# A change to a kernel

A Trainium2 kernel in Tile. Each change is traced through the code before it is run; then its result is given, and at the end why.

## The inputs

From the reference program:

~~~python
D_MODEL = 1024
BATCH = 1
SEQ = 256
DEPTH = 1
GRID_W = 64
CTX_LEN = 256
EPS = 1e-6
ROPE_THETA = 10000.0
Q_BLOCK = 128
DIFF_HEADS = 4
DIFF_HEAD_DIM = 64
DIFF_V_DIM = 2 * DIFF_HEAD_DIM
DIFF_WIDTH = DIFF_HEADS * DIFF_V_DIM
DIFF_SCALE = DIFF_HEAD_DIM ** -0.5
MLA_HEADS = 4
MLA_NOPE = 128
MLA_ROPE = 64
MLA_V = 128
MLA_Q_RANK = 256
MLA_KV_RANK = 128
MLA_WIDTH = MLA_HEADS * MLA_V
MLA_SCALE = (MLA_NOPE + MLA_ROPE) ** -0.5
MIX_WIDTH = DIFF_WIDTH + MLA_WIDTH
ROPE_PAIRS = DIFF_HEAD_DIM // 4
IN_SPLITS = (DIFF_HEADS * 2 * DIFF_HEAD_DIM,
             DIFF_HEADS * 2 * DIFF_HEAD_DIM,
             DIFF_HEADS * DIFF_V_DIM,
             MLA_Q_RANK,
             MLA_KV_RANK,
             MLA_ROPE)
IN_COLS = sum(IN_SPLITS)
N_EXPERTS = 32
TOP_K = 4
D_FF = 1024
SWIGLU_LIMIT = 7.0
SWIGLU_ALPHA = 1.702
MOE_BLOCK = 128
POOL_WINDOWS = (2, 4, 8, 16)
POOL_GROUP = D_MODEL // 8
POOL_WIDTH = len(POOL_WINDOWS) * POOL_GROUP
DIL_HEADS_PER_GROUP = 4
S5_CH = 16
def setup_inputs(seed=0):
    out = dict(first_inputs(seed))
    for name, value in second_inputs(seed + 1).items():
        if name != "x":
            out[name + "_2"] = value
    return out
def setup_inputs(seed=0):
    import zlib
    import numpy as np
    out = dict(_drawn_inputs(seed))
    spreads = {}
    factors = {'attn_norm_w': 3.099,
     'q_norm_w': 8.0,
     'kv_norm_w': 8.0,
     'lambda_q1': 3.338,
     'lambda_q2': 200.0,
     'lambda_k2': 3.135,
     'subln_w': 3.532,
     'router_b': 10.663,
     'b1': 8.0,
     'b2': 8.0,
     'attn_norm_g_2': 4.152,
     'pool_scale_2': 6.681,
     's5_a_re_2': 64.0,
     's5_a_im_2': 31.4,
     's5_log_dt_2': 33.096,
     's5_b_re_2': 43.752,
     's5_b_im_2': 44.896,
     's5_c_re_2': 44.16,
     's5_c_im_2': 43.416,
     'ffn_norm_g_2': 13.331,
     'final_norm_g_2': 22.829,
     'rel_bias_2': 3.505}
    for name, (base, spread) in spreads.items():
        noise = np.random.default_rng([zlib.crc32(name.encode()), seed]).standard_normal(out[name].shape)
        drawn = base * np.exp(spread * noise) if base else spread * noise
        out[name] = jnp.asarray(drawn.astype(out[name].dtype))
    for name, factor in factors.items():
        out[name] = (out[name] * factor).astype(out[name].dtype)
    return out
~~~

## The kernel

This version passes the check below. Parts that the changes do not touch are left out, as marked.

~~~python
import math
from contextlib import ExitStack
import numpy as np
import concourse.bass as bass
import concourse.tile as tile
from concourse import mybir
F32 = mybir.dt.float32
F32R = mybir.dt.float32r
BF16 = mybir.dt.bfloat16
I32 = mybir.dt.int32
U32 = mybir.dt.uint32
AF = mybir.ActivationFunctionType
OP = mybir.AluOpType
AX = mybir.AxisListType
PSUM = bass.MemoryType.PSUM
DRAM = bass.MemoryType.DRAM
D = 1024
KB = 8
T = 256
EPS = 1e-6
LAM_INIT = 0.8 - 0.6 * math.exp(0.0)
N_EXP = 32
N_EARLY = 2
LAST = "GLGGBGBBB"
ADA = {8: (4,)}, (5, 6, 7, 8), (9, 10, 11)
MORE = ("q", "k0", "k1", "r", "b2", "b0", "b1", "v0", "v1")
# ... lines 27 to 36 stand in the diff
HID2 = 2816
SUB = 1024
C_ID, C_SEL, C_PERM, C_COS, C_SIN, C_PRE, C_P, C_SUF, C_NEG, C_MUL, C_IOTA, C_M4, C_M2, C_G2, C_BACK, C_INV, C_END = (
    int(z) for z in np.cumsum([0, 128, 2, 128, 256, 256, 128, 2, 128, 128, 128, 256, 4, 2, 2, 128, 1024]))
def shape_constants():
    f = np.float32
    c = np.zeros((128, C_END), f)
    i = np.arange(128)
    c[:, C_ID:C_SEL] = np.eye(128, dtype=f)
    c[:, C_SEL:C_PERM] = (i % 32)[:, None] == np.arange(2)[None, :]
    pos = i % 32
    partner = np.where(pos < 16, i + 16, i - 16)
    sign = np.where(pos < 16, -1.0, 1.0).astype(f)
    c[partner, C_PERM + i] = sign
    tok = np.arange(256)
    inv = (f(10000.0) ** (-np.arange(16, dtype=f) / f(16))).astype(f)
    axis = (i % 64) // 32
    place = np.where(axis[:, None] == 0, (tok // 64)[None, :], (tok % 64)[None, :]).astype(f)
    ang = (place * inv[i % 16][:, None]).astype(f)
    c[:, C_COS:C_SIN] = np.cos(ang)
    c[:, C_SIN:C_PRE] = np.sin(ang) * np.where(i % 32 < 16, f(-1.0), f(1.0))[:, None]
    c[:, C_PRE:C_P] = (i[:, None] < i[None, :]).astype(f)
    c[:, C_P:C_SUF] = i[:, None] + np.array([[0, 128]])
    c[:, C_SUF:C_NEG] = -(i[:, None] >= i[None, :]).astype(f)
    c[:, C_NEG:C_MUL] = np.where(i[:, None] < i[None, :], 0.0, -1e30).astype(f)
    c[:, C_MUL:C_IOTA] = (i[:, None] < i[None, :]).astype(f)
    c[:, C_IOTA:C_M4] = tok[None, :]
    c[:, C_M4:C_M2] = (i // 32)[:, None] == np.arange(4)[None, :]
    c[:, C_M2:C_G2] = (i // 64)[:, None] == np.arange(2)[None, :]
    c[:, C_G2:C_BACK] = (i // 16 % 2)[:, None] == np.arange(2)[None, :]
    c[:, C_BACK:C_INV] = np.eye(128, dtype=f)[::-1]
    for g, w in enumerate((2, 4, 8, 16)):
        c[:, C_INV + g * 256:C_INV + g * 256 + 256] = f(1.0) / np.minimum(tok + 1, w).astype(f)[None, :]
    j = np.arange(384)
    dist = 255 - j
    dd = np.clip(dist, 0, None)
    df = np.maximum(dd, 1).astype(f)
    large = 16 + (np.log(df / f(16)) / f(math.log(2048 / 16)) * f(16)).astype(np.int32)
    bucket = np.where(dd < 16, dd, np.minimum(large, 31))
    hot = np.zeros((32, 384), f)
    hot[bucket, j] = 1.0
    mask = np.zeros((12, 384), f)
    for h in range(12):
        ok = dist >= 0
        if h < 4:
            ok = ok & (dist <= 128)
        else:
            ok = ok & (dist % (4 if h < 8 else 16) == 0)
        mask[h] = np.where(ok, 0.0, -1e30)
    return c, hot, mask
class Chunk:
    def __init__(self, pieces, nk, nc_, more=False):
        self.pieces, self.nk, self.nc, self.more = pieces, nk, nc_, more
        self.tile, self.left = None, 0
class Place:
    def __init__(self, make, more=False, once=False):
        self.make, self.more, self.once, self.chunk = make, more, once, None
class Ring:
    def __init__(self, parts):
        self.parts = parts
    def __call__(self):
        self.parts = self.parts[1:] + self.parts[:1]
        return self.parts[-1]
class Stream:
    def __init__(self, K, raw, plan, look):
        self.K, self.look = K, look
        self.plan, self.item = iter(plan), None
        self.ahead, self.ready, self.last = [], [], None
        self.raws = [Place(lambda dt=F32: raw.tile([128, 2 * SUB], dt, name="raw", tag="raw")) for _ in range(4)]
        self.split, self.apart, self.kept, self.held = None, [], [], []
        self.use([])
    def use(self, others, first=True):
        self.places = others + self.raws if first else self.raws + others
    def add(self, others):
        self.places = others + self.places
    def load(self, n=99):
        nc = self.K.nc
        for _ in range(n):
            item = self.item or next(self.plan, None)
            self.item = item
# ... lines 117 to 132 left out
            while item is not None and item[0] is ch:
# ... lines 134 to 169 left out
    def get(self, hold=False):
# ... lines 171 to 173 left out
        while len(self.ready) < self.look + 1 and self.emit():
# ... lines 175 to 187 left out
    def free(self):
        while self.kept:
# ... lines 190 to 205 left out
class Kern:
# ... lines 207 to 270 left out
    def run(self, upto=9):
        tc, nc = self.tc, self.nc
        with ExitStack() as st:
            self.const = st.enter_context(tc.tile_pool(name="const", bufs=1, reuse_waits="tile"))
            self.keep = st.enter_context(tc.tile_pool(name="keep", bufs=2, reuse_waits="tile"))
# ... lines 276 to 279 left out
            with tc.tile_pool(name="early", bufs=1, side="right", reuse_waits="tile") as self.early, \
                    tc.tile_pool(name="big", bufs=1, side="right", reuse_waits="tile") as self.big:
# ... lines 282 to 288 left out
    def weights(self, upto):
# ... lines 290 to 292 left out
        if upto > 2:
            while not self.past:
# ... lines 295 to 378 left out
    def block1(self):
        tc, nc, A = self.tc, self.nc, self.A
        with ExitStack() as st:
# ... lines 382 to 386 left out
            self.xaT = self.keep.tile([128, KB, T], F32, name="xaT", tag="xT")
# ... lines 388 to 398 left out
            def drain(gens):
                gens = list(gens)
                while gens:
# ... lines 402 to 533 left out
    def prep_x(self):
# ... lines 535 to 538 left out
        self.xT = self.keep.tile([128, KB, T], F32, name="xT", tag="xT")
# ... lines 540 to 936 left out
    def moe(self):
        tc = self.tc
        with ExitStack() as st:
# ... lines 940 to 946 left out
            with tc.tile_pool(name="ps2a", bufs=1, space=PSUM, side="right", reuse_waits="tile") as pt:
# ... lines 948 to 951 left out
    def plan_moe(self):
        self.order = [0, 1] + [None] * (N_EXP - 2)
        for g in GROUPS:
            for p in g:
                while self.order[p] is None:
# ... lines 957 to 1008 left out
    def order_experts(self, ps, wa):
# ... lines 1010 to 1092 left out
        if SLIM < N_EXP:
            nc.vector.memset(self.room[:, SLIM:], 32.0)
# ... lines 1095 to 1152 left out
    def hidden_start(self, h, pick, n, q0=0):
# ... lines 1154 to 1158 left out
        else:
            sel = [pick[:, q0 + i:q0 + i + 1].to_broadcast([128, 128]) for i in range(len(h))]
# ... lines 1161 to 1163 left out
    def hidden_add(self, out, x, w, last, q0=0):
        w = w.rearrange("p (g q f) -> p g q f", g=2, q=4)
        for q, p in enumerate(out):
            self.nc.tensor.matmul(p, x, w[:, :, q0 + q, :], start=False, stop=last, skip_group_check=True)
    def turn_act(self, ps, v, at, q0, n):
# ... lines 1169 to 1174 left out
        nc.vector.tensor_copy(at[:, 2 * q0:2 * q0 + 2 * m, :].rearrange("p (a i) s -> p i a s", a=m),
                              p.rearrange("p i (a s) -> p i a s", a=m))
    def out_banks(self, ps, n):
        py = [ps.tile([128, 512 if n > 32 else 256], F32, name="py", tag="m", bufs=2) for _ in range(2 if n == 128 else 1)]
# ... lines 1179 to 1196 left out
                ys.append([y])
            else:
                y = self.m.tile([128, 2, 512], F32R, name="yw", tag="P", bufs=2) if o == 0 else None
                ys.append([y[:, i, :] for i in range(2)] if o == 0 else
                          [self.m.tile([128, 512], F32R, name="yh", tag=f"yh{i}", bufs=1) for i in range(2)])
                hi, lo, p, g = *ys[-1], py[o], inf[:, 0:1]
            self.marks = (nc.scalar.activation(hi, p, AF.Copy, scale=g),
                          nc.vector.scalar_tensor_tensor(out=lo, in0=p, scalar=g, in1=hi.bitcast(F32), op0=OP.mult,
                                                         op1=OP.subtract))
        return ys
    def combine(self, acc, ys, back, n):
        kw = dict(start=False, stop=False, skip_group_check=True)
        if n == 32:
            for j in range(2):
                for y in ys:
                    for a in range(4):
                        r = slice(32 * a, 32 * a + 32)
                        self.nc.tensor.matmul(acc[:, 2 * a + j, :], y[r, j * 128:j * 128 + 128], back[r, :], **kw)
            return
        for b in range(KB):
            cs = slice(b % 4 * 128, b % 4 * 128 + 128)
            for y in ys[b // 4]:
                self.nc.tensor.matmul(acc[:, b, :], y[:, cs], back, **kw)
    def slots(self, ranks, n, place):
        P = self.m.tile([128, 2, len(ranks), 128], F32, name="P", tag="P", bufs=2)
        src = self.iotas[n]
        for i, rank in enumerate(ranks):
            for t in range(2):
                self.mark = self.nc.vector.tensor_scalar(out=P[:, t, i, :], in0=src, scalar1=rank[:, t, :], scalar2=None,
                                                         op0=OP.is_equal).ins
        return P, Place(lambda: self.place(f"b{3 + place}", [128, len(ranks), KB, n], F32))
    def experts(self, S, ps, pa, wa, first):
        tc, nc, A, wk = self.tc, self.nc, self.A, self.m
        groups = GROUPS
        size = [128 if g[0] in WIDE else 32 if g[0] >= SLIM else 64 for g in groups]
        seq = [q for g in groups for q in g]
        P, xe = {}, {}
        tasks = []
        def later(subs, fn, *args):
            tasks.append([subs, fn, args])
        aside, beat = iter(()), 0
        def tick():
            nonlocal beat
            beat += 1
            for t in list(tasks):
                t[0] -= 1
                if t[0] <= 0:
                    tasks.remove(t)
                    t[1](*t[2])
            if beat % 2 == 0:
                next(aside, None)
        def know(j):
            if j < len(seq):
                z = seq[j]
                self.order[z] = nc.values_load(self.which[:, z:z + 1], engines=(mybir.EngineType.SP,),
                                               min_val=0, max_val=N_EXP - 1)
        xe[0] = first
        order = self.order_experts(ps, self.wa)
        with tc.issue_after(self.mark.ins):
            self.hidden_bias(self.biases[0])
        self.acc = acc = pa.tile([128, KB, T], F32, name="acc")
        def biases():
            for b in range(KB):
                nc.tensor.matmul(acc[:, b, :], self.biases[1][:, b * 128:(b + 1) * 128], self.GT, start=(b % 2 == 0), stop=False,
                                 skip_group_check=True)
        j = 0
        for g, places in enumerate(groups):
            more = g + 1 < len(groups)
            n = size[g]
            nb = next(z for z in (4, 2) if z * len(groups[g + 1]) * size[g + 1] <= 512) if more else 0
            todo = list(range(0, KB, nb)) if more else []
            for i, q in enumerate(places):
                if j:
                    know(j + 2)
                if i == 0 and g == 2:
                    with tc.issue_after(self.mark):
                        self.load_mix()
                if i == 0 and g == 4:
                    aside = self.mix_first(ps)
                x = xe[g][:, i]
# ... lines 1277 to 1287 stand in the diff
                    self.hidden_start(h, pick, n, q0)
                    for k in range(KB):
                        if q0 == 0:
                            ws.append(S.get(n == 128))
                        self.hidden_add(out, x[:, k, :], ws[k][:, 0, :], k == KB - 1, q0)
                        if q0:
                            S.release()
                        tick()
                        if j == 0:
                            if next(order, "end") == "end":
                                order = iter((0,) * 99)
                                wa.close()
                                know(2)
                            continue
                        if q0 == 0 and k == 2:
                            inf, back = self.slot_info(ps, P[g][:, :, i, :], lambda t: self.GI[:, t, q, :])
                            if i == 0 and more:
                                P[g + 1], xe[g + 1] = self.slots([self.rank[:, :, z:z + 1] for z in groups[g + 1]],
                                                                 size[g + 1], (g + 1) % 2)
                        elif q0 or k > 3:
                            if n == 128 or k % 2:
# ... lines 1309 to 1315 stand in the diff
                        else:
                            self.turn_act(ps, v, at, y, n)
                if j == 0:
                    P[0], _ = self.slots([self.rank[:, :, z:z + 1] for z in groups[0]], 64, 0)
                    inf, back = self.slot_info(ps, P[g][:, :, i, :], lambda t: self.GI[:, t, q, :])
                    P[1], xe[1] = self.slots([self.rank[:, :, z:z + 1] for z in groups[1]], size[1], 1)
                    biases()
                    S.add([Place(lambda: self.place("c", [128, 2 * SUB], F32))])
                py, out = self.out_banks(ps, n)
                for s in range(4):
                    w = S.get()
                    for k in range(2):
                        kk = 2 * s + k
                        self.out_add(out, at[:, kk, :], w[:, k, :], kk)
                    tick()
                later(2, self.combine, acc, self.scaled(py, inf, n), back, n)
                j += 1
        while tasks:
            tick()
        for _ in aside:
            pass
        self.past = True
        S.use([])
        S.load(1)
        with self.after(self.marks):
            S.set_apart(2)
        self.overflow(ps)
    def overflow(self, ps):
        tc, nc, wk = self.tc, self.nc, self.m
        most = nc.values_load(self.most, min_val=0, max_val=T)
        with tc.If(most > 0):
            nc.vector.memset(self.turn_no, 0.0)
            with tc.For_i(0, 2 * N_EXP, 1) as _:
                one = wk.tile([128, N_EXP], F32, name="one", tag="sg", bufs=2)
                low = wk.tile([128, N_EXP], F32, name="one2", tag="sg", bufs=2)
                nc.vector.tensor_scalar(out=one, in0=self.place2, scalar1=self.turn_no, scalar2=None, op0=OP.is_equal)
                nc.vector.tensor_scalar(out=low, in0=self.place2, scalar1=1.0, scalar2=self.turn_no, op0=OP.add, op1=OP.is_equal)
                f = wk.tile([128, 16], F32, name="ovf", tag="ovf")
                junk = wk.tile([128, N_EXP], F32, name="junk", tag="v", bufs=2)
                def take(src, out):
                    nc.vector.scalar_tensor_tensor(out=junk[:src.shape[0]], in0=src, scalar=1.0, in1=one[:src.shape[0]],
                                                   op0=OP.mult, op1=OP.mult, accum_out=out)
                nc.vector.tensor_reduce(out=f[:, 0:1], in_=low, axis=AX.X, op=OP.add)
                nc.vector.tensor_tensor(out=one, in0=one, in1=low, op=OP.add)
                take(self.which_f, f[0:1, 1:2])
                take(self.over_f, f[0:1, 2:3])
                nc.vector.scalar_tensor_tensor(out=f[0:1, 3:4], in0=f[0:1, 0:1], scalar=-128.0, in1=f[0:1, 2:3],
                                               op0=OP.mult, op1=OP.add)
                nc.vector.tensor_scalar(out=f[0:1, 3:4], in0=f[0:1, 3:4], scalar1=0.0, scalar2=None, op0=OP.max)
                ints = wk.tile([1, 2], I32, name="ints", tag="ints")
                nc.vector.tensor_copy(ints[:, 0:1], f[0:1, 1:2])
                nc.vector.tensor_copy(ints[:, 1:2], f[0:1, 3:4])
                here = nc.values_load(ints[:, 1:2], min_val=0, max_val=T)
                with tc.If(here > 0):
                    e = nc.values_load(ints[:, 0:1], engines=(mybir.EngineType.SP,), min_val=0, max_val=N_EXP - 1)
                    self.rest(ps, e, f, take)
                nc.vector.tensor_scalar(out=self.turn_no, in0=self.turn_no, scalar1=1.0, scalar2=None, op0=OP.add)
    def rest(self, ps, e, f, take):
        nc, wk = self.nc, self.m
        P = wk.tile([128, 2, 1, 128], F32, name="P", tag="P", bufs=2)
        gi = wk.tile([128, 2, 2], F32, name="gi", tag="gi")
        pk = wk.tile([128, 4], F32R, name="pk", tag="pk")
        take(self.room, f[:, 1:2])
        nc.vector.scalar_tensor_tensor(out=f[:, 1:2], in0=f[:, 0:1], scalar=128.0, in1=f[:, 1:2], op0=OP.mult, op1=OP.add)
        for t in range(2):
            take(self.rank[:, t, :], f[:, 4 + t:5 + t])
            nc.vector.tensor_tensor(out=f[:, 4 + t:5 + t], in0=f[:, 4 + t:5 + t], in1=f[:, 1:2], op=OP.subtract)
            nc.vector.tensor_scalar(out=P[:, t, 0, :], in0=self.iota[:, :128], scalar1=f[:, 4 + t:5 + t], scalar2=None,
                                    op0=OP.is_equal)
            take(self.GI[:, t, :, 0], gi[:, t, 0:1])
            nc.vector.tensor_copy(gi[:, t, 1:2], self.GI[:, t, 0, 1:2])
        for q in range(4):
            take(self.pick[:, q, :].bitcast(F32), f[:, 6 + q:7 + q])
            nc.vector.tensor_copy(pk[:, q:q + 1], f[:, 6 + q:7 + q])
        n = 128
        plan = [z[0] for z in self.expert_plan(e)]
        def weights(i):
            ch = plan[i]
            w = self.place("k0", [128, 2048], F32).rearrange("p (k f) -> p k f", k=ch.nk)
            for _, src in ch.pieces:
# ... lines 1396 to 1402 left out
        for q0 in (0, 2):
            h, out = self.hidden_banks(ps, n)
            self.hidden_start(h, pk, n, q0)
            for k in range(KB):
                self.hidden_add(out, xe[:, 0, k, :], weights(k)[:, 0, :], k == KB - 1, q0)
            for a in range(2):
                self.turn_act(ps, self.act_chunk(h[a]), at, q0 + a, n)
        py, out = self.out_banks(ps, n)
# ... lines 1411 to 1421 left out
    def block2(self):
        tc, nc, A = self.tc, self.nc, self.A
        with ExitStack() as st:
# ... lines 1425 to 1428 left out
            with tc.tile_pool(name="mix3", bufs=1, reuse_waits="tile") as wk:
                self.xp = xp
                with tc.tile_pool(name="ps2c", bufs=1, space=PSUM, reuse_waits="tile") as ps:
                    self.b2 = (wk, ps)
                    u5 = self.norm_first(S)
                with tc.tile_pool(name="ps3", bufs=1, space=PSUM, reuse_waits="tile") as ps:
# ... lines 1435 to 1440 left out
            with tc.tile_pool(name="ffn3", bufs=1, reuse_waits="tile") as wk, tc.tile_pool(name="ps4", bufs=1, space=PSUM, reuse_waits="tile") as ps:
# ... lines 1442 to 1522 left out
    def norm_first(self, S):
        nc = self.nc
        wk, ps = self.b2
        self.x1T = x = self.keep.tile([128, KB, T], F32, name="x1T", tag="xT")
# ... lines 1527 to 1634 left out
    def mix(self, S, bg, u5):
# ... lines 1636 to 1689 left out
        while 2 not in self.ys:
            next(att)
        self.xbT = self.keep.tile([128, KB, T], F32, name="xbT", tag="xT")
# ... lines 1693 to 1702 left out
        merged = self.keep.tile([128, KB, T], F32, name="merged", tag="xT")
        for i, b in enumerate((0, 2, 1, 3)):
# ... lines 1705 to 1707 left out
            for z in LAST if b == 3 else "G" * 4 + "B" * nk:
                if z == "L":
                    while s5 in bg:
# ... lines 1711 to 1713 left out
                if z == "B":
                    while b not in self.ys:
# ... lines 1716 to 1773 left out
        h0 = self.keep.tile([128, 2, 2 * N_EARLY, T], F32R, name="h0", tag="xT")
# ... lines 1775 to 1802 left out
    def attend(self):
        yield from self.pool_mix()
        yield from self.stick()
        while self.go < 3:
# ... lines 1807 to 1858 left out
    def stick(self):
# ... lines 1860 to 1867 left out
        for h in range(4):
            while self.go < 1 + h // 2:
# ... lines 1870 to 1893 left out
            while self.sv is None:
# ... lines 1895 to 2092 left out
    def s5(self, u):
# ... lines 2094 to 2162 left out
        while self.done < 1:
# ... lines 2164 to 2262 left out
~~~

## The check

Each version is built for the chip and then run in the instruction-level simulator with its race detector on. The run must end, and the outputs must be finite and agree with the reference within bounds. A version can fail by a data race, a semaphore race, a deadlock, NaN or inf, wrong values, a read of memory that it has not written, or a refusal by the build. The simulator fills memory that was never written with NaN and refuses most reads of bytes that still belong to an earlier tile. Tile gives a tile its slot at its first write; tiles of one tag take their slots in the order in which the code first writes them, while other ready work may be reordered; a deadlock over slots is found when the kernel is built.

## Change 1, to the kernel above

~~~diff
--- before.py
+++ after.py
@@ -27,10 +27,10 @@
 S5X = 20, 3
 NX = 1
 WIDE = (2, 3, 4)
-SLIM = 17
+SLIM = N_EXP
 _MID = [list(range(p, min(p + 4, SLIM))) for p in range(5, SLIM, 4)]
 _SLIM = [list(range(p, min(p + 4, N_EXP))) for p in range(SLIM, N_EXP, 4)]
-GROUPS = [[0, 1], _SLIM[0], [2], _SLIM[1], [3], _SLIM[2], [4]] + _MID + _SLIM[3:]
+GROUPS = [[0, 1], _MID[0], [2], _MID[1], [3], _MID[2], [4]] + _MID[3:] + _SLIM
 LIMIT = 7.0
 ALPHA = 1.702
 SIG_LIMIT = 1.0 / (1.0 + math.exp(-ALPHA * LIMIT))
@@ -1277,11 +1277,13 @@
                 at = wk.tile([128, KB, n], F32, name="at", tag="at", bufs=1)
                 pick = self.pick[:, :, q] if g else self.pick0[:, :, q]
                 keep = len(todo) * (len(places) - 1 - i) // len(places)
-                def gathers(keep):
-                    if len(todo) > keep:
+                def gathers(keep, all=False):
+                    while len(todo) > keep:
                         if isinstance(xe[g + 1], Place):
                             xe[g + 1] = xe[g + 1].make()
                         self.gather(ps, P[g + 1], xe[g + 1], todo.pop(0), nb, size[g + 1], len(groups[g + 1]))
+                        if not all:
+                            break
                 ws = []
                 for q0 in ((0, 2) if n == 128 else (0,)):
                     h, out = self.hidden_banks(ps, n)
@@ -1309,7 +1311,7 @@
                                 gathers(keep)
                     vs = [(self.act_chunk(z), q0 + y * (128 // n)) for y, z in enumerate(h)]
                     if j:
-                        gathers(keep)
+                        gathers(keep, q0 + 2 > 2 or n < 128)
                     for v, y in vs:
                         if q0 + 2 == 2 and n == 128:
                             later(3, self.turn_act, ps, v, at, y, n)
~~~

### Trace

1. The diff, in order.
   - `SLIM = N_EXP`: alters `_MID`, `_SLIM`, `size`, and the guard on `self.room[:, SLIM:]`.
   - `GROUPS`: alters the order of the groups, hence `P`, `xe`, tags `b3`/`b4` and the gather banks.
   - `gathers(keep, all=False)`: an `if` becomes a `while` with a conditional `break`.
   - The call after `vs`: passes `q0 + 2 > 2 or n < 128`.

2. Group lists. `range(5, 32, 4)` gives starts 5, 9, 13, 17, 21, 25, 29, so `_MID` has six groups of four and [29, 30, 31]. `range(32, 32, 4)` is empty, so `_SLIM` is []. `GROUPS` is [0,1], [5..8], [2], [9..12], [3], [13..16], [4], [17..20], [21..24], [25..28], [29..31]. Every rank from 0 to 31 occurs once. Sizes are 64, 64, 128, 64, 128, 64, 128, 64, 64, 64, 64. No size is 32. The wide experts stay at the same j (6, 11 and 16), so the `S.get(n == 128)` holds keep their places in the sequence.

3. Are expert numbers known before their use? `plan_moe` walks the same `GROUPS`, waiting `while self.order[p] is None`, and `seq` is built from it too. `know(2)` sets order[5]; j = 1 calls `know(3)` for order[6]; the lead is two as before. The order agrees on both sides.

4. Gather bank width. For a next group of 4×64, z=4 gives 1024 and z=2 gives 512, so `nb` = 2 and `todo` = [0,2,4,6]. One gather is 512 fp32, 2048 bytes, exactly a bank; the Trainium skill's PSUM page allows 512 columns per matmul. For 1×128, `nb` = 4 and `todo` = [0,4]. For 3×64, z=4 gives 768, so `nb` = 2 at 384 columns. All fit.

5. Do all four gathers of group 1 finish before `x = xe[g][:, i]`? Group 0, j = 0: `continue` skips the loop's gathers and `if j` skips the later one. Then `xe[1]` becomes a Place. At j = 1, keep = 4*0//2 = 0; k = 5 and k = 7 issue two. The old single call would leave one. The new call has n = 64, so `all` is true and the loop takes both left. `todo` is empty and `xe[1]` is a tile. Without the third hunk this would have left blocks unwritten; it does not.

6. Other transitions.
   - 64→128, group 1: keep is 1, 1, 0, 0. Place 0 issues one at k = 5, place 2 the other.
   - 128→64, group 2: keep 0; k = 4, 5, 6, 7 in q0 = 0 issue all four, after `slots` at k == 2.
   - 64→64, group 7: keep 3, 2, 1, 0, one per place.
   - Group 9 to the last: four gathers, same keeps.
   - Group 10: `more` false, `todo` empty, and `len(todo) > keep` is 0 > 0, false.

   The `while` always ends: each pass pops one item.

7. Storage of `xe`. [128, 4, 8, 64] F32 is 8192 bytes per partition. The earlier version already made this shape on `b4` for group 7 and `b3` for group 8. Group 1 now uses `b4` at this size earlier. `place` is left out; no printed line gives a different live user of `b4` at that point.

8. Tag `P`, two slots. `P` is 4096 bytes in both versions; `yw` is 4096 as well. Could `yw` block against `P[g]` and `P[g+1]`? In a wide group `slot_info` reads `P[g]` at k == 2, before `scaled`, and the gathers of `P[g+1]` come earlier too. The next `slots` is at k == 2, while `later(2, self.combine...)` fires at k == 1, so `yw` is released first. For size 64, the branch selecting its y tile is unprinted, but four-place groups followed by another size-64 group existed already with both `P` live. The 64→128 case holds the same two tiles over four places, like the former 32→128 case.

9. `self.room`. The guarded memset vanishes since 32 < 32 is false. Capacity 32 must become 64 for ranks 17 to 31. The base fill lies in the gap; the tail memset appears as an override following it, and a bound written with `SLIM` now reaches 32. `rest` reads `room` over all 32 columns. Unprinted, with no sign of a gap.

10. Size-64 arithmetic. `combine` takes the `ys[b // 4]` path, `py` is 512 wide, and one bank suffices. `self.iotas[64]` is already used by `slots(..., 64, 0)`. Three ranks at size 64 is a new combination; `gather` receives all its dimensions as arguments.

11. Weighing. The riskiest access is the read of `xe[1]` at group 1, closed by the `all` loop. Remaining risk sits in unseen `place`, `gather` and the `room` fill. The forecast is that the version passes.

Verdict before the run: it passes the check (chance of passing: 80 in 100).

### Result

The version passed the check. It also gave the right result on a Trainium2 chip.

## Why change 1 passed

A near version read memory that it had not written, or went out of bounds:

~~~text
RuntimeError: Attempt to read data for sbuf tensor at_b4_2770 (id: 329) accessed memory that's potentially conflicting with
  - at_b4_2471 (line 461, 
~~~

From that version to this one:

~~~diff
--- before.py
+++ after.py
@@ -1278,9 +1278,11 @@
                 pick = self.pick[:, :, q] if g else self.pick0[:, :, q]
                 keep = len(todo) * (len(places) - 1 - i) // len(places)
-                def gathers(keep):
-                    if len(todo) > keep:
+                def gathers(keep, all=False):
+                    while len(todo) > keep:
                         if isinstance(xe[g + 1], Place):
                             xe[g + 1] = xe[g + 1].make()
                         self.gather(ps, P[g + 1], xe[g + 1], todo.pop(0), nb, size[g + 1], len(groups[g + 1]))
+                        if not all:
+                            break
                 ws = []
                 for q0 in ((0, 2) if n == 128 else (0,)):
@@ -1310,5 +1312,5 @@
                     vs = [(self.act_chunk(z), q0 + y * (128 // n)) for y, z in enumerate(h)]
                     if j:
-                        gathers(keep)
+                        gathers(keep, q0 + 2 > 2 or n < 128)
                     for v, y in vs:
                         if q0 + 2 == 2 and n == 128:
~~~

The fragile place is the handover from group 0 to group 1. Before the change, `GROUPS[1]` had four ranks of size 32, so `nb` was 4 and `todo` was [0, 4]: two gathers. With `SLIM = N_EXP` it has four ranks of size 64, so `nb` is 2 and `todo` is [0, 2, 4, 6]: four gathers.

The pass `j == 0` issues none, because of `continue` and `if j:`. In the pass `j == 1`, `keep` is 0 and k = 5 and k = 7 issue two. A single closing call makes three and leaves block 6, which covers k-blocks 6 and 7 of `xe[1]`. The next group then reads them through `x[:, k, :]`. The line that prevents this is `gathers(keep, q0 + 2 > 2 or n < 128)` with `while len(todo) > keep`, which takes both remaining entries.

The near version lacks exactly these lines. Its refused read is on a `b4` tile, and `slots(..., 1)` puts `xe[1]` on `b4`. All other transitions reach their count without the loop, so `xe[1]` is the only `xe` tile that the near version leaves short; the message itself does not name the group. The rule comes from the stated check and the message: most reads of bytes that still belong to an earlier tile are refused, and this one was. The near version on a chip: not run.

The trace in hindsight. The forecast was right. Step 5 decided it: it counted two gathers at k = 5 and k = 7, one more from the old call, and one left over, and closed this with the new loop. Step 4 supplies the widths, and they hold. Step 6 is false in its keeps, because `keep` is computed anew at each place from the current `len(todo)`, which has already shrunk. For 64→128 the keeps are 1, 0, 0, 0, so place 0 issues one gather and place 1 the other, not place 2. For 64→64, and for group 9 to the last, they are 3, 1, 0, 0, so the places issue one, two, one and none, not one each. Its conclusion still holds: every one of these transitions empties `todo` before the next group. Step 7 rested on the left-out `place`, step 8 partly on an unprinted branch for the y tile, step 9 on the unseen base fill of `room`, and step 10 on the unseen body of `gather`. The pass and the correct chip run show no fault from these under the tested inputs. They do not show what the left-out lines say, nor that an overflow beyond `room` was exercised.

To carry over. When a change of group size raises the number of gathers, count the calls that each transition actually makes against the length of `todo`, above all where the first pass skips them.
